# A change to a kernel

A Trainium2 kernel in raw Bass. Each change is traced through the code before it is run; then its result is given, and at the end why.

## The inputs

From the reference program:

~~~python
D_MODEL = 1024
BATCH = 1
SEQ = 256
DEPTH = 2
HEAD_DIM = 64
N_HEADS = D_MODEL // HEAD_DIM
SB_HEADS = N_HEADS // 4
DIL_HEADS = N_HEADS - SB_HEADS
DIL_PATTERNS = ((128, 1), (512, 4), (2048, 16))
DIL_GROUP_HEADS = DIL_HEADS // len(DIL_PATTERNS)
OUT_WIDTH = (SB_HEADS + DIL_GROUP_HEADS) * HEAD_DIM
BLOCK = 128
N_BUCKETS = 32
MAX_DISTANCE = 2048
D_FF = 2816
RWKV_HEAD = 64
RWKV_HEADS = D_MODEL // RWKV_HEAD
D_DECAY_LORA = 64
D_AAA_LORA = 64
D_GATE_LORA = 160
NORM_EPS = 1e-6
GN_EPS = 64e-5
NEG_INF = -1e30
N_EVEN = (DEPTH + 1) // 2
N_ODD = DEPTH // 2
D_PLE = 256
D_POOL = 512
D_CONV = D_MODEL - D_POOL
POOL_WINDOWS = (2, 4, 8, 16)
N_POOL_GROUPS = len(POOL_WINDOWS)
POOL_GROUP_DIM = D_POOL // N_POOL_GROUPS
CONV_WIDTH = 31
D_IN_PROJ = D_POOL + 2 * D_CONV
D_FF_DENSE = 2816
N_EXPERTS = 8
TOP_K = 2
D_FF_EXPERT = 3584
N_DENSE = (DEPTH + 1) // 2
N_MOE = DEPTH // 2
DEEPNORM_ALPHA = (2.0 * DEPTH) ** 0.25
DEEPNORM_BETA = (8.0 * DEPTH) ** -0.25
def setup_inputs(seed=0):
    out = dict(first_inputs(seed))
    for name, value in second_inputs(seed + 1).items():
        if name != "x":
            out[name + "_2"] = value
    return out
def setup_inputs(seed=0):
    import zlib
    import numpy as np
    out = dict(_drawn_inputs(seed))
    spreads = {}
    factors = {'attn_q_norm': 7.901,
     'attn_k_norm': 7.716,
     'rw_w1': 8.0,
     'rw_w2': 8.0,
     'rw_a2': 2.903,
     'rw_kk': 80.579,
     'rw_lnx_b': 8.0,
     'pool_scale_2': 23.347,
     'conv_b_2': 6.582,
     'conv_ln_g_2': 27.573,
     'conv_ln_b_2': 29.994}
    for name, (base, spread) in spreads.items():
        noise = np.random.default_rng([zlib.crc32(name.encode()), seed]).standard_normal(out[name].shape)
        drawn = base * np.exp(spread * noise) if base else spread * noise
        out[name] = __import__('jax').numpy.asarray(drawn.astype(out[name].dtype))
    for name, factor in factors.items():
        out[name] = (out[name] * factor).astype(out[name].dtype)
    return out
~~~

## The kernel

This version passes the check below. Parts that the changes do not touch are left out, as marked.

~~~python
from contextlib import ExitStack
import numpy as np
# ... lines 3 to 8 stand in the diff
P = 128
D = 1024
T = 256
KT = D // P
TT = T // P
D_FF = 2816
D_FF_EXPERT = 3584
N_EXPERTS = 8
CHUNK = 256
UNIT = KT * CHUNK
HEAD = 64
# ... lines 20 to 22 left out
N_GROUPS = len(DIL_PATTERNS)
GROUP_HEADS = DIL_HEADS // N_GROUPS
# ... lines 25 to 31 left out
PAD_CONV = CONV_WIDTH - 1
# ... lines 33 to 39 stand in the diff
    ("rw_kk", KT), ("rw_ka", KT), ("rw_rk", KT), ("rw_lnx_g", KT), ("rw_lnx_b", KT),
    ("attn_q_norm", 1), ("attn_k_norm", 1), ("pool_scale_2", 8), ("conv_w_2", 2 * CONV_WIDTH * 4),
# ... lines 42 to 44 left out
PARAM_AT = {}
# ... lines 46 to 53 left out
CONST_AT = {}
# ... lines 55 to 58 left out
N_LOGIT = P + 2 * P
def constant_arrays():
    row, col = np.arange(P)[:, None], np.arange(P)[None, :]
    c = np.zeros((P, N_CONST), np.float32)
    def put(name, value):
        at = CONST_AT[name]
# ... lines 65 to 76 left out
    before = (row < col).astype(np.float32)
# ... lines 78 to 88 left out
    upto = (same & (row <= col)).astype(np.float32)
# ... lines 90 to 99 left out
    return {"consts": c, "stick_mask": stick, "dilated_mask": dil, "rwkv_masks": rw,
            "inverse_count": np.ascontiguousarray(count), "expert_rows": pick.reshape(N_EXPERTS, -1)}
def bucket_of_distance():
# ... lines 103 to 108 stand in the diff
    def wait(self, *tokens):
        for token in tokens:
            if token is None:
                continue
            semaphore, value = token
            if self.waited.get(id(semaphore), 0) < value:
                self.waited[id(semaphore)] = value
                self.handle.wait_ge(semaphore, value)
    def counts(self, instruction):
        instruction.then_inc(self.semaphore, 1)
        self.count += 1
# ... lines 120 to 139 stand in the diff
        mean = sb("mean", T)
        bank = [ctx.enter_context(nc.psum_tensor(f"bank{i}", [P, 512], F32)) for i in range(8)]
        pe = Engine(nc.tensor, sem("pe_done"))
        dve = Engine(nc.vector, sem("dve_done"))
# ... lines 144 to 150 stand in the diff
        def load_small(engine, dst, src):
# ... lines 152 to 166 stand in the diff
            at = CONST_AT[name]
            return const[:, at:at + dict(CONSTS)[name]]
        ident, ones, head_ones, later = con("ident"), con("ones"), con("head_ones"), con("later")
        def blk(tile, k, w=T):
            return tile[:, k * w:(k + 1) * w]
        free = [None] * 8
        turn = [0]
        def next_bank():
            turn[0] += 1
            i = 4 + turn[0] % 4
            pe.wait(free[i])
            return i
        def mm(dst, lhsT, rhs, start, stop, shared=False):
            return nc.tensor.matmul(dst, lhsT, rhs, start=start, stop=stop, skip_group_check=shared)
        params_in = load_small(act, param[:, :], dram["params"])
        consts_in = load_small(act, const[:, :], dram["consts"])
        x_in = load_small(act, x[:, :], dram["x"])
# ... lines 184 to 190 stand in the diff
                if square:
                    act.wait(source_tokens[k], state["sq_read"])
                    token = act.counts(nc.scalar.activation(blk(sq, k), blk(source, k), ACT.Square))
                    pe.wait(token)
                    piece = blk(sq, k)
                else:
                    pe.wait(source_tokens[k])
                    piece = blk(source, k)
# ... lines 199 to 203 left out
        def reciprocal_std(b, done, n, eps):
            act.wait(done, dve.now())
            t = act.counts(nc.scalar.activation(std[:, :], bank[b][:, 0:T], ACT.Sqrt, bias=con(eps), scale=1.0 / n))
# ... lines 207 to 219 stand in the diff
            t = act.counts(nc.scalar.mul(mean[:, :], bank[b][:, 0:T], 1.0 / (n_k * P)))
            free[b] = t
            dve.wait(t)
            centred = [dve.counts(nc.vector.tensor_tensor(blk(z, k), blk(z, k), mean[:, :], ALU.subtract))
                       for k in range(n_k)]
            b, done = feature_mean(centred, z, n_k, ones, True)
# ... lines 226 to 299 stand in the diff
            for c in range(KT):
                dve.wait(done[c // 2])
                t = dve.counts(nc.vector.scalar_tensor_tensor(
                    blk(x, c), bank[c // 2][:, (c % 2) * T:(c % 2 + 1) * T], scale, blk(x, c),
                    ALU.mult, ALU.add))
# ... lines 305 to 314 stand in the diff
                             blk(src, k), k == 0, k == KT - 1)
# ... lines 316 to 321 stand in the diff
            bias = arena[:, 3 * A:3 * A + GROUP_HEADS * N_GROUPS * N_LOGIT]
            at = 3 * A + GROUP_HEADS * N_GROUPS * N_LOGIT
            dmask = arena[:, at:at + N_GROUPS * N_LOGIT]
            at += N_GROUPS * N_LOGIT
            smask = arena[:, at:at + N_LOGIT]
# ... lines 327 to 333 stand in the diff
            smask_in = load_small(act, smask, dram["stick_mask"])
# ... lines 335 to 340 left out
            def to_sbuf(tile, block, b, done):
                act.wait(done)
                t = act.counts(nc.scalar.copy(tile[:, block * T:(block + 2) * T], bank[b][:, :]))
# ... lines 344 to 364 stand in the diff
                i = norm_at[0] % 2
# ... lines 366 to 368 left out
                dve.wait(token, norm_read[i])
                piece = blk(tile, block)
# ... lines 371 to 375 left out
                act.wait(done, dve.now())
                t = act.counts(nc.scalar.activation(s_s, bank[b][:, 0:T], ACT.Sqrt, bias=con("eps_rms"),
                                                    scale=1.0 / HEAD))
# ... lines 379 to 381 left out
                dve.wait(t)
# ... lines 383 to 399 stand in the diff
            for i in range(3):
# ... lines 401 to 406 left out
            merged_tokens = []
            for h in range(SB_HEADS):
                rows = slice(HEAD * (h % 2), HEAD * (h % 2) + HEAD)
# ... lines 410 to 459 left out
            for j in range(GROUP_HEADS):
# ... lines 461 to 532 left out
                act.wait(done)
# ... lines 534 to 551 stand in the diff
            A = KT * T
            r, kx, v, ld, a, g = (arena[:, i * A:(i + 1) * A] for i in range(6))
# ... lines 554 to 560 stand in the diff
            xx3 = xx.rearrange("p (k t) -> p k t", k=KT)
            dve.wait(*h_tokens)
            dve.wait(pe.now(), act.now())
# ... lines 564 to 567 left out
            def mixed(which, i):
                dve.wait(xm_read[i])
                return [dve.counts(nc.vector.scalar_tensor_tensor(
                    blk(xm[i], k), blk(xx, k), col("rw_mix", which * KT + k), blk(xn, k), ALU.mult, ALU.add))
# ... lines 572 to 578 stand in the diff
                xm_read[i] = done
# ... lines 580 to 588 left out
            n_in, w_in = take("lora_in", 0, P, 2 * KT * HEAD)
            n_out, w_out = take("lora_out", 0, HEAD, 2 * D)
            lt = {}
            for i, (tokens, src, func) in enumerate(((tok_w, xm[1], ACT.Tanh), (tok_a, xm[0], ACT.Copy))):
                b = next_bank()
                for k in range(KT):
                    pe.wait(tokens[k])
# ... lines 596 to 605 left out
            for i, (dst, offset) in enumerate(((ld, "rw_w0"), (a, "rw_a0"))):
                pe.wait(lt[i])
                for c in range(0, KT, 2):
# ... lines 609 to 615 left out
                    for j in range(2):
                        t = act.counts(nc.scalar.activation(blk(dst, c + j), bank[b][:, j * T:(j + 1) * T],
                                                            ACT.Sigmoid, bias=col(offset, c + j), scale=1.0))
# ... lines 619 to 625 stand in the diff
            n, w = take("gate_out", 0)
            pe.wait(t)
            for c in range(0, KT, 2):
# ... lines 629 to 636 left out
                t = act.counts(nc.scalar.copy(g[:, c * T:(c + 2) * T], bank[b][:, :]))
# ... lines 638 to 648 stand in the diff
                     ("Ti", T), ("TiT", T), ("X", T), ("Xs", P), ("U", P), ("S", P), ("WC", 4)]
            assert sum(n for name, n in names if name not in elsewhere) <= slot_cols
            final = [None] * KT
            def pair(kt, slot):
                at = 6 * A + slot * slot_cols
# ... lines 654 to 688 left out
                act.wait(dve.now())
# ... lines 690 to 697 left out
                pe.wait(dve.now(), free[b1])
# ... lines 699 to 881 left out
            while queue or running:
                for slot in range(2):
                    if slot not in running and queue:
                        running[slot] = pair(queue.pop(0), slot)
                    if slot in running and next(running[slot], "end") == "end":
                        del running[slot]
# ... lines 888 to 894 stand in the diff
                                                           bank[b][:, j * T:(j + 1) * T], ALU.add))
                    tokens.append(t)
                free[b] = t
            return tokens
        def pool_conv_mixer(layer, x_tokens):
            A = KT * T
            UP = T + PAD_POOL
            VP = T + PAD_CONV
            at = [0]
            def piece(n):
                at[0] += n
                return arena[:, at[0] - n:at[0]]
            up, s_a, s_b = piece(4 * UP), piece(4 * UP), piece(4 * UP)
            vp, val = piece(4 * VP), piece(4 * T)
            y = piece(4 * T)
            cat = piece(A)
# ... lines 911 to 913 left out
            gate = piece(4 * T)
            act.wait(pe.now(), dve.now(), pool.now())
# ... lines 916 to 918 left out
            pool.wait(pe.now(), dve.now(), act.now())
# ... lines 920 to 935 stand in the diff
                dve.wait(t, t_val)
                for j in range(2):
                    g = 2 * u + j
# ... lines 939 to 945 stand in the diff
# ... lines 946 to 949 left out
            for i, w in enumerate(POOL_WINDOWS):
                half = w // 2
                dst = spare[i]
# ... lines 953 to 978 left out
            cat_tok = [None] * KT
            pe.wait(t)
            for u in range(2):
                b = next_bank()
                for j in range(2):
                    g = 2 * u + j
                    ins = mm(bank[b][:, j * T:(j + 1) * T], w[:, g * P:(g + 1) * P], blk(dd, g), True, True)
                done = pe.counts(ins)
# ... lines 987 to 1022 stand in the diff
                    z_tok.append(dve.counts(nc.vector.scalar_tensor_tensor(
# ... lines 1024 to 1026 left out
        def norm_to_x(z, z_tok, gain, bias, layer):
            def finish(k):
                t = dve.counts(nc.vector.scalar_tensor_tensor(blk(z, k), blk(z, k), col(gain, layer * KT + k),
                                                              rstd[:, :], ALU.mult, ALU.mult))
# ... lines 1031 to 1037 stand in the diff
                dve.wait(done[c // 2])
# ... lines 1039 to 1042 left out
        def router(x_tokens):
            A = KT * T
            rows = arena[0:N_EXPERTS, 0:N_EXPERTS * P]
# ... lines 1046 to 1048 left out
            act.wait(pe.now(), dve.now(), pool.now())
# ... lines 1050 to 1053 left out
            for tt in range(TT):
                for k in range(KT):
                    pe.wait(x_tokens[k])
# ... lines 1057 to 1103 left out
        def per_layer_gate(layer, x_tokens):
            A = KT * T
# ... lines 1106 to 1124 stand in the diff
                dve.wait(t, p_done)
# ... lines 1126 to 1128 left out
            dve.wait(t, pe.now())
            return [dve.counts(nc.vector.tensor_tensor(blk(x, k), blk(x, k), blk(prod, k), ALU.add))
                    for k in range(KT)]
        def store(x_tokens):
            nat = arena[:, 0:TT * D]
            act.wait(pe.now(), dve.now(), pool.now())
            for tt in range(TT):
                for half in range(2):
                    b = next_bank()
                    for i in range(4):
                        k = 4 * half + i
                        pe.wait(x_tokens[k])
# ... lines 1141 to 1148 left out
            nc.scalar.dma_start(out.rearrange("(s p) d -> p s d", p=P),
                                nat.rearrange("p (s d) -> p s d", s=TT)).then_inc(out_written, 16)
            act.wait((out_written, 16))
        names1 = ("ffn_w_gate", "ffn_w_up", "ffn_w_down")
        FFN_UNITS = D_FF // CHUNK
# ... lines 1154 to 1193 stand in the diff
    return np.ascontiguousarray(w.transpose(0, 3, 2, 1, 4)).reshape(-1, P, UNIT)
# ... lines 1195 to 1200 left out
def lay_out(inp):
# ... lines 1202 to 1204 left out
    cols = []
# ... lines 1206 to 1221 left out
    d["lora_in"] = np.concatenate([k_tiles(inp["rw_w1"]), k_tiles(inp["rw_a1"])], axis=1)[None]
# ... lines 1223 to 1232 left out
    rows = []
    for j in range(GROUP_HEADS):
        for tile in range(TT):
            dist = tile * P + np.arange(P)[:, None] - np.arange(P * (tile + 1))[None, :]
            at = bucket[np.maximum(dist, 0)]
# ... lines 1238 to 1241 left out
def kernel(**inputs):
# ... lines 1243 to 1245 left out
    nc = bacc.Bacc("TRN2", target_bir_lowering=False, num_devices=1)
# ... lines 1247 to 1252 stand in the diff
~~~

## The check

Each version is built for the chip and then run in the instruction-level simulator with its race detector on. The run must end, and the outputs must be finite and agree with the reference within bounds. A version can fail by a data race, a semaphore race, a deadlock, NaN or inf, wrong values, a read of memory that it has not written, or a refusal by the build. The simulator fills memory that was never written with NaN and refuses most reads of bytes that still belong to an earlier tile.

## Change 1, to the kernel above

~~~diff
--- before.py
+++ after.py
@@ -3,6 +3,7 @@
 import concourse.bass as bass
 from concourse import mybir
 F32 = mybir.dt.float32
+F32R = mybir.dt.float32r
 ALU = mybir.AluOpType
 ACT = mybir.ActivationFunctionType
 AX_X = mybir.AxisListType.X
@@ -33,7 +34,10 @@
 POOL_WINDOWS = (2, 4, 8, 16)
 PAD_POOL = 16
 ALPHA = 4.0 ** 0.25
-RING = 8
+ARENA = 23296
+RAW_SLOTS = 3
+HALVES = 4
+HALF = UNIT // 2
 LEVELS = (2, 4, 8, 16, 32)
 PARAMS = [
     ("ffn_norm", 4 * KT), ("mix_norm", 2 * KT), ("rw_mix", 6 * KT), ("rw_w0", KT), ("rw_a0", KT),
@@ -103,6 +107,42 @@
     d = np.arange(T)
     large = 16 + (np.log(np.maximum(d, 1) / 16.0) / np.log(MAX_DISTANCE / 16.0) * 16).astype(np.int64)
     return np.where(d < 16, d, np.minimum(large, N_BUCKETS - 1))
+def stream_order():
+    order = []
+    def several(name, first, n, split=True):
+        order.extend((name, i, split) for i in range(first, first + n))
+    def ffn(gate, up, down, first, n):
+        for i in range(n + 1):
+            if i < n:
+                order.extend([(gate, first + i, True), (up, first + i, True)])
+            if i > 0:
+                order.append((down, first + i - 1, True))
+    n_ffn, n_expert = D_FF // CHUNK, D_FF_EXPERT // CHUNK
+    ffn("ffn_w_gate", "ffn_w_up", "ffn_w_down", 0, n_ffn)
+    several("attn_w_in", 0, 12)
+    several("attn_w_out", 0, 2)
+    ffn("ffn_w_gate", "ffn_w_up", "ffn_w_down", n_ffn, n_ffn)
+    ffn("ffn_w_gate", "ffn_w_up", "ffn_w_down", 2 * n_ffn, n_ffn)
+    for name in ("rw_wr", "rw_wk", "rw_wv"):
+        several(name, 0, 4, False)
+    for name in ("lora_in", "lora_out", "gate_in", "gate_out"):
+        several(name, 0, 1, False)
+    several("rw_wo", 0, 4, False)
+    ffn("ffn_w_gate", "ffn_w_up", "ffn_w_down", 3 * n_ffn, n_ffn)
+    for layer in range(2):
+        several("w_in_2", 6 * layer + 2, 4)
+        several("w_in_2", 6 * layer, 2)
+        several("pool_w_2", layer, 1, False)
+        several("conv_pw_2", layer, 1)
+        several("w_out_2", 4 * layer, 4)
+        if layer == 0:
+            ffn("dense_w1_2", "dense_w3_2", "dense_w2_2", 0, n_ffn)
+        else:
+            for e in range(N_EXPERTS):
+                ffn("exp_w1_2", "exp_w3_2", "exp_w2_2", e * n_expert, n_expert)
+        several("ple_w_2", layer, 1)
+        several("ple_gate_w_2", 4 * layer, 4)
+    return order
 class Engine:
     def __init__(self, handle, semaphore):
         self.handle, self.semaphore, self.count, self.waited = handle, semaphore, 0, {}
@@ -120,20 +160,22 @@
         return self.semaphore, self.count
     def now(self):
         return (self.semaphore, self.count) if self.count else None
-def kernel_body(nc, dram, out):
+def kernel_body(nc, dram, out, stop=None):
     with ExitStack() as ctx:
-        def sb(name, cols):
-            return ctx.enter_context(nc.sbuf_tensor(name, [P, cols], F32))
+        def sb(name, cols, dtype=F32):
+            return ctx.enter_context(nc.sbuf_tensor(name, [P, cols], dtype))
         def sem(name):
             return ctx.enter_context(nc.semaphore(name))
-        ring = sb("weight_ring", RING * UNIT)
+        raw = sb("raw_weights", RAW_SLOTS * UNIT)
+        w_hi, w_lo = sb("weights_hi", HALVES * HALF, F32R), sb("weights_lo", HALVES * HALF, F32R)
+        s_hi, s_lo = sb("source_hi", KT * T, F32R), sb("source_lo", KT * T, F32R)
+        h_hi, h_lo = sb("hidden_hi", 4 * T, F32R), sb("hidden_lo", 4 * T, F32R)
         x = sb("x_T", KT * T)
         xn = sb("normed_T", KT * T)
         sq = sb("squares", KT * T)
-        arena = sb("arena", 12 * KT * T)
+        arena = sb("arena", ARENA)
         param = sb("params", N_PARAM)
         const = sb("consts", N_CONST)
-        h_buf = sb("hidden", 4 * T)
         act_buf = sb("activated", 4 * T)
         std = sb("std", T)
         rstd = sb("rstd", T)
@@ -144,7 +186,9 @@
         act = Engine(nc.scalar, sem("act_done"))
         pool = Engine(nc.gpsimd, sem("pool_done"))
         sp = Engine(nc.sync, sem("sp_done"))
-        slot_landed = [sem(f"slot_landed{i}") for i in range(RING)]
+        slot_landed = [sem(f"slot_landed{i}") for i in range(RAW_SLOTS)]
+        split_ready = sem("split_ready")
+        split_read = sem("split_read")
         small_landed = sem("small_landed")
         out_written = sem("out_written")
         small_count = [0]
@@ -152,15 +196,67 @@
             engine.handle.dma_start(dst, src).then_inc(small_landed, 16)
             small_count[0] += 16
             return small_landed, small_count[0]
-        units = []
+        stream = stream_order()
+        halves = [(n, s) for n, (_, _, split) in enumerate(stream) if split for s in range(2)]
+        raw_read = [None] * len(stream)
+        position = {"unit": 0, "half": 0, "split": 0, "limit": len(halves)}
+        def landed(n):
+            return slot_landed[n % RAW_SLOTS], 16 * (n // RAW_SLOTS + 1)
         def take(name, i=0, rows=P, cols=UNIT):
-            n = len(units)
-            units.append([dram[name][i, 0:rows, 0:cols], rows, cols, None])
-            pe.wait((slot_landed[n % RING], 16 * (n // RING + 1)))
-            at = (n % RING) * UNIT
-            return n, ring[0:rows, at:at + cols]
+            n = position["unit"]
+            position["unit"] += 1
+            assert stream[n] == (name, i, False), (stream[n], name, i)
+            split_ahead(position["half"] + HALVES, n)
+            pe.wait(landed(n))
+            at = (n % RAW_SLOTS) * UNIT
+            return n, raw[0:rows, at:at + cols]
         def give_back(n, token):
-            units[n][3] = token
+            raw_read[n] = token
+        def split_ahead(upto, current):
+            while position["split"] < min(upto, position["limit"]):
+                j = position["split"]
+                n, part = halves[j]
+                if n > current + RAW_SLOTS - 1:
+                    break
+                src = raw[:, (n % RAW_SLOTS) * UNIT + part * HALF:(n % RAW_SLOTS) * UNIT + (part + 1) * HALF]
+                at = slice((j % HALVES) * HALF, (j % HALVES + 1) * HALF)
+                act.wait(landed(n))
+                if j >= HALVES:
+                    act.wait((split_read, j - HALVES + 1))
+                t = act.counts(nc.scalar.copy(w_hi[:, at], src))
+                dve.wait(t)
+                nc.vector.tensor_tensor(w_lo[:, at], src, w_hi[:, at].bitcast(F32), ALU.subtract)\
+                    .then_inc(split_ready, 1)
+                if part == 1:
+                    raw_read[n] = (split_ready, j + 1)
+                position["split"] += 1
+        def take_half(name, i, part):
+            j = position["half"]
+            position["half"] += 1
+            if part == 1:
+                position["unit"] += 1
+            n, p = halves[j]
+            assert (stream[n], p) == ((name, i, True), part), (stream[n], p, name, i, part)
+            split_ahead(j + HALVES, n)
+            pe.wait((split_ready, j + 1))
+            at = slice((j % HALVES) * HALF, (j % HALVES + 1) * HALF)
+            return w_hi[:, at], w_lo[:, at]
+        def half_read(ins):
+            ins.then_inc(split_read, 1)
+            return split_read, position["half"]
+        def mm3(dst, w, at, src, src_at, start, stop, shared, moving_weights=False):
+            for i, (a, b) in enumerate(((0, 0), (0, 1), (1, 0))):
+                lhsT, rhs = (src[b][:, src_at], w[a][:, at]) if moving_weights else (w[a][:, at], src[b][:, src_at])
+                ins = mm(dst, lhsT, rhs, start and i == 0, stop and i == 2, shared)
+            return ins
+        source = (s_hi, s_lo)
+        hidden = (h_hi, h_lo)
+        def split_block(pair, k, piece, token):
+            act.wait(token, state["source_read"] if pair is source else None)
+            t = act.counts(nc.scalar.copy(blk(pair[0], k), piece))
+            dve.wait(t)
+            return dve.counts(nc.vector.tensor_tensor(blk(pair[1], k), piece, blk(pair[0], k).bitcast(F32),
+                                                      ALU.subtract))
         def col(name, i=0, rows=P):
             return param[0:rows, PARAM_AT[name] + i:PARAM_AT[name] + i + 1]
         def con(name):
@@ -184,7 +280,7 @@
         small_in = x_in
         for e in (pe, dve, act, pool):
             e.wait(small_in)
-        state = {"xn_read": None, "sq_read": None}
+        state = {"sq_read": None, "source_read": None}
         def feature_mean(source_tokens, source, n_k, matrix, square):
             b = next_bank()
             for k in range(n_k):
@@ -207,13 +303,16 @@
             free[b] = t
             dve.wait(t)
             return dve.counts(nc.vector.reciprocal(rstd[:, :], std[:, :]))
-        def rms_norm(x_tokens, gain, first):
+        def rms_norm(x_tokens, gain, first, split=True):
             b, done = feature_mean(x_tokens, x, KT, ones, True)
             r = reciprocal_std(b, done, D, "eps_rms")
-            dve.wait(r, state["xn_read"])
-            return [dve.counts(nc.vector.scalar_tensor_tensor(
+            dve.wait(r)
+            tokens = [dve.counts(nc.vector.scalar_tensor_tensor(
                 blk(xn, k), blk(x, k), col(gain, first + k), rstd[:, :], ALU.mult, ALU.mult))
                 for k in range(KT)]
+            if split:
+                tokens = [split_block(source, k, blk(xn, k), tokens[k]) for k in range(KT)]
+            return tokens
         def layer_norm(z, z_tokens, n_k, write):
             b, done = feature_mean(z_tokens, z, n_k, ones, False)
             act.wait(done, dve.now())
@@ -226,74 +325,69 @@
             r = reciprocal_std(b, done, n_k * P, "eps_ln")
             dve.wait(r)
             return [write(k) for k in range(n_k)]
-        def down(n, w, i_h, h_tokens, c_first, c_last):
+        h_read = [None, None]
+        def down(name, i, h_half, h_tokens, first, last):
             done = [None] * 4
-            for c in range(KT):
-                for b in range(2):
-                    pe.wait(h_tokens[b])
-                    if c_first and b == 0 and c % 2 == 0:
+            for b in range(2):
+                w = take_half(name, i, b)
+                pe.wait(h_tokens[b])
+                for c in range(KT):
+                    start = first and b == 0 and c % 2 == 0
+                    if start:
                         pe.wait(free[c // 2])
-                    start = c_first and b == 0 and c % 2 == 0
-                    ins = mm(bank[c // 2][:, (c % 2) * T:(c % 2 + 1) * T],
-                             w[:, b * D + c * P:b * D + (c + 1) * P], blk(h_buf, 2 * i_h + b),
-                             start, c_last and b == 1, True)
-                if c == KT - 1 or (c_last and c % 2):
-                    done[c // 2] = pe.counts(ins)
-            give_back(n, done[3])
+                    at = (2 * h_half + b) * T
+                    ins = mm3(bank[c // 2][:, (c % 2) * T:(c % 2 + 1) * T], w, slice(c * P, (c + 1) * P),
+                              hidden, slice(at, at + T), start, last and b == 1, True)
+                    if last and b == 1 and c % 2 and c < KT - 1:
+                        done[c // 2] = pe.counts(ins)
+                done[3] = half_read(ins)
+            h_read[h_half] = done[3]
             return done
-        h_read = [None, None]
-        def gated_ffn(src, src_tokens, names, first_unit, n_chunks, scale=None, begin=True, end=True):
+        def gated_ffn(src_tokens, names, first_unit, n_chunks, scale=None, begin=True, end=True):
             gate_name, up_name, down_name = names
             waiting = None
-            done = None
             for i in range(n_chunks):
-                half = i % 2
-                bs = [4 + 2 * half, 5 + 2 * half]
+                side = i % 2
+                bs = [4 + 2 * side, 5 + 2 * side]
+                both = [None, None]
                 for part, name in ((0, gate_name), (1, up_name)):
-                    n, w = take(name, first_unit + i)
-                    for b in range(2):
-                        if part == 0:
-                            pe.wait(free[bs[b]])
-                        for k in range(KT):
-                            pe.wait(src_tokens[k])
-                            ins = mm(bank[bs[b]][:, part * T:(part + 1) * T],
-                                     w[:, k * CHUNK + b * P:k * CHUNK + (b + 1) * P], blk(src, k),
-                                     k == 0, k == KT - 1)
-                        if part == 1:
-                            token = pe.counts(ins)
-                            if b == 0:
-                                first_done = token
-                            else:
-                                both_done = (first_done, token)
-                    give_back(n, None)
-                    last_n = n
-                    if part == 0:
-                        gate_n = n
-                give_back(gate_n, both_done[1])
-                give_back(last_n, both_done[1])
+                    for s in range(2):
+                        w = take_half(name, first_unit + i, s)
+                        for b in range(2):
+                            if part == 0 and s == 0:
+                                pe.wait(free[bs[b]])
+                            for k4 in range(KT // 2):
+                                k = s * KT // 2 + k4
+                                pe.wait(src_tokens[k])
+                                ins = mm3(bank[bs[b]][:, part * T:(part + 1) * T], w,
+                                          slice(k4 * CHUNK + b * P, k4 * CHUNK + (b + 1) * P),
+                                          source, slice(k * T, (k + 1) * T), k == 0, k == KT - 1, False)
+                            if part == 1 and s == 1 and b == 0:
+                                both[0] = pe.counts(ins)
+                        token = half_read(ins)
+                both[1] = token
+                state["source_read"] = token
                 h_tokens = []
                 for b in range(2):
-                    j = 2 * half + b
-                    act.wait(both_done[b], dve_read_act[j])
-                    t = act.counts(nc.scalar.activation(blk(act_buf, j), bank[bs[b]][:, 0:T], ACT.Silu))
-                    dve.wait(t, h_read[half])
-                    t = dve.counts(nc.vector.tensor_tensor(blk(h_buf, j), blk(act_buf, j),
-                                                           bank[bs[b]][:, T:2 * T], ALU.mult))
-                    dve_read_act[j] = t
+                    j = 2 * side + b
+                    piece = blk(act_buf, j)
+                    act.wait(both[b], dve_read_act[j])
+                    t = act.counts(nc.scalar.activation(piece, bank[bs[b]][:, 0:T], ACT.Silu))
+                    dve.wait(t)
+                    t = dve.counts(nc.vector.tensor_tensor(piece, piece, bank[bs[b]][:, T:2 * T], ALU.mult))
                     free[bs[b]] = t
                     if scale is not None:
                         dve.wait(t)
-                        t = dve.counts(nc.vector.tensor_tensor(blk(h_buf, j), blk(h_buf, j), scale, ALU.mult))
+                        t = dve.counts(nc.vector.tensor_tensor(piece, piece, scale, ALU.mult))
+                    act.wait(h_read[side])
+                    t = split_block(hidden, j, piece, t)
+                    dve_read_act[j] = t
                     h_tokens.append(t)
                 if waiting is not None:
-                    n, w = take(down_name, first_unit + i - 1)
-                    done = down(n, w, (i - 1) % 2, waiting, begin and i == 1, False)
-                    h_read[(i - 1) % 2] = done[3]
+                    done = down(down_name, first_unit + i - 1, (i - 1) % 2, waiting, begin and i == 1, False)
                 waiting = h_tokens
-            n, w = take(down_name, first_unit + n_chunks - 1)
-            done = down(n, w, (n_chunks - 1) % 2, waiting, begin and n_chunks == 1, end)
-            h_read[(n_chunks - 1) % 2] = done[3]
-            return done
+            return down(down_name, first_unit + n_chunks - 1, (n_chunks - 1) % 2, waiting,
+                        begin and n_chunks == 1, end)
         dve_read_act = [None] * 4
         def add_residual(done, scale, base=None, dst=None):
             tokens = []
@@ -305,10 +399,10 @@
                 free[c // 2] = t
                 tokens.append(t)
             return tokens
-        def project_T(name, i, src, src_tokens, n_blocks=2):
+        def project_raw(name, i, src, src_tokens):
             n, w = take(name, i)
             b = next_bank()
-            for j in range(n_blocks):
+            for j in range(2):
                 for k in range(KT):
                     pe.wait(src_tokens[k])
                     ins = mm(bank[b][:, j * T:(j + 1) * T], w[:, k * CHUNK + j * P:k * CHUNK + (j + 1) * P],
@@ -316,6 +410,37 @@
             done = pe.counts(ins)
             give_back(n, done)
             return b, done
+        def project_T(name, i, src_tokens, tokens_first=False):
+            b = next_bank()
+            for s in range(2):
+                w = take_half(name, i, s)
+                for j in range(2):
+                    for k4 in range(KT // 2):
+                        k = s * KT // 2 + k4
+                        pe.wait(src_tokens[k])
+                        at = slice(k4 * CHUNK + j * P, k4 * CHUNK + (j + 1) * P)
+                        src_at = slice(k * T, (k + 1) * T)
+                        if tokens_first:
+                            at = slice(k4 * CHUNK, (k4 + 1) * CHUNK)
+                            src_at = slice(k * T + j * P, k * T + (j + 1) * P)
+                        ins = mm3(bank[b][:, j * T:(j + 1) * T], w, at, source, src_at,
+                                  k == 0 and j == 0, k == KT - 1, True, tokens_first)
+                done = half_read(ins)
+            state["source_read"] = done
+            return b, done
+        def row_product(name, i, pair, first_block, tokens, first, last):
+            for s in range(2):
+                w = take_half(name, i, s)
+                pe.wait(tokens[s])
+                for c in range(KT):
+                    start = first and s == 0 and c % 2 == 0
+                    if start:
+                        pe.wait(free[c // 2])
+                    at = (first_block + s) * T
+                    ins = mm3(bank[c // 2][:, (c % 2) * T:(c % 2 + 1) * T], w, slice(c * P, (c + 1) * P),
+                              pair, slice(at, at + T), start, last and s == 1, True)
+                done = half_read(ins)
+            return done
         def attention(src_tokens, x_tokens):
             A = KT * T
             Q, K, V = arena[:, 0:A], arena[:, A:2 * A], arena[:, 2 * A:3 * A]
@@ -327,7 +452,7 @@
             at += N_LOGIT
             merged = arena[:, at:at + 4 * T]
             at += 4 * T
-            work = arena[:, at:12 * A]
+            work = arena[:, at:ARENA]
             act.wait(pe.now(), dve.now(), pool.now())
             bias_in = load_small(act, bias, dram["rel_bias"])
             dmask_in = load_small(act, dmask, dram["dilated_mask"])
@@ -344,21 +469,12 @@
                 free[b] = t
                 return t
             def v_unit(i, block):
-                n, w = take("attn_w_in", i)
-                b = next_bank()
-                for tt in range(TT):
-                    for k in range(KT):
-                        pe.wait(src_tokens[k])
-                        ins = mm(bank[b][:, tt * T:(tt + 1) * T], xn[:, k * T + tt * P:k * T + (tt + 1) * P],
-                                 w[:, k * CHUNK:(k + 1) * CHUNK], k == 0, k == KT - 1)
-                done = pe.counts(ins)
-                give_back(n, done)
+                b, done = project_T("attn_w_in", i, src_tokens, True)
                 act.wait(done)
                 for tt in range(TT):
                     t = act.counts(nc.scalar.copy(V[:, tt * D + block * T:tt * D + (block + 1) * T],
                                                   bank[b][:, tt * T:(tt + 1) * T]))
                 free[b] = t
-                state["xn_read"] = done
                 return t
             norm_at = [0]
             def head_norm(tile, block, token, gain):
@@ -383,17 +499,17 @@
                 return dve.counts(nc.vector.scalar_tensor_tensor(piece, piece, col(gain), s_r,
                                                                  ALU.mult, ALU.mult))
             norm_read = [None, None]
-            b, done = project_T("attn_w_in", 0, xn, src_tokens)
+            b, done = project_T("attn_w_in", 0, src_tokens)
             sq_ready = to_sbuf(Q, 0, b, done)
-            b, done = project_T("attn_w_in", 1, xn, src_tokens)
+            b, done = project_T("attn_w_in", 1, src_tokens)
             sk_ready = to_sbuf(K, 0, b, done)
             sv_ready = v_unit(2, 0)
             raw = {}
             for i in range(3):
-                b, done = project_T("attn_w_in", 3 + i, xn, src_tokens)
+                b, done = project_T("attn_w_in", 3 + i, src_tokens)
                 raw["q", i] = to_sbuf(Q, 2 + 2 * i, b, done)
             for i in range(3):
-                b, done = project_T("attn_w_in", 6 + i, xn, src_tokens)
+                b, done = project_T("attn_w_in", 6 + i, src_tokens)
                 raw["k", i] = to_sbuf(K, 2 + 2 * i, b, done)
                 for j in range(2):
                     ready["q", 2 * i + j] = head_norm(Q, 2 + 2 * i + j, raw["q", i], "attn_q_norm")
@@ -534,18 +650,10 @@
                 t = act.counts(nc.scalar.copy(merged[rows, block * T:(block + 1) * T], o_bank[rows, 0:T]))
                 free[ob] = t
                 merged_tokens.append(t)
+            m_tok = [split_block(source, k, blk(merged, k), merged_tokens[2 * k + 1]) for k in range(4)]
             for u in range(2):
-                n, w = take("attn_w_out", u)
-                pe.wait(*merged_tokens[4 * u:4 * u + 4])
-                pe.wait(*free[0:4])
-                for c in range(KT):
-                    for i in range(2):
-                        start = u == 0 and i == 0 and c % 2 == 0
-                        ins = mm(bank[c // 2][:, (c % 2) * T:(c % 2 + 1) * T],
-                                 w[:, i * D + c * P:i * D + (c + 1) * P], blk(merged, 2 * u + i),
-                                 start, u == 1 and i == 1, True)
-                done = pe.counts(ins)
-                give_back(n, done)
+                done = row_product("attn_w_out", u, source, 2 * u, m_tok[2 * u:2 * u + 2], u == 0, u == 1)
+            state["source_read"] = done
             return add_residual([done] * 4, 1.0)
         dil_read = [None, None]
         def rwkv(h_tokens):
@@ -554,7 +662,7 @@
             xx = arena[:, 6 * A:7 * A]
             xm = [arena[:, 7 * A:8 * A], arena[:, 8 * A:9 * A]]
             lora = arena[:, 9 * A:9 * A + 4 * T]
-            masks = arena[:, 12 * A - 11 * P:12 * A]
+            masks = arena[:, ARENA - 11 * P:ARENA]
             act.wait(pe.now(), dve.now(), pool.now())
             masks_in = load_small(act, masks, dram["rwkv_masks"])
             h3 = xn[:, :].rearrange("p (k t) -> p k t", k=KT)
@@ -572,7 +680,7 @@
                     for k in range(KT)]
             def full(name, i, tokens, dst):
                 for u in range(4):
-                    b, done = project_T(name, u, xm[i], tokens)
+                    b, done = project_raw(name, u, xm[i], tokens)
                     act.wait(done)
                     t = act.counts(nc.scalar.copy(dst[:, 2 * u * T:(2 * u + 2) * T], bank[b][:, :]))
                     free[b] = t
@@ -619,7 +727,7 @@
                     free[b] = t
             give_back(n_out, done)
             da_ready = t
-            b, done = project_T("gate_in", 0, xm[1], tok_g)
+            b, done = project_raw("gate_in", 0, xm[1], tok_g)
             act.wait(done)
             t = act.counts(nc.scalar.activation(lora[:, 2 * T:4 * T], bank[b][:, :], ACT.Sigmoid))
             free[b] = t
@@ -638,11 +746,10 @@
                 free[b] = t
             give_back(n, done)
             g_ready = t
-            state["xn_read"] = pe.now()
             for e in (pe, dve, act, pool):
                 e.wait(pe.now(), dve.now(), act.now(), pool.now(), masks_in)
             y_out = r
-            slot_cols = (12 * A - 11 * P - 6 * A) // 2
+            slot_cols = (ARENA - 11 * P - 6 * A) // 2
             elsewhere = {"Ti": (xn, 0), "TiT": (xn, T), "X": (xn, 2 * T), "BH": (xn, 3 * T), "sc": (sq, 0)}
             names = [("kk", T), ("tmp", T), ("bonus", T), ("cum", T), ("grow", T), ("ar", 2 * T), ("bt", T),
                      ("kt", T), ("hat", T), ("BH", T), ("KH", T), ("VN", T), ("sc", 4 * T), ("lev", 5 * T),
@@ -888,7 +995,7 @@
             act.wait(pe.now(), dve.now(), pool.now())
             tokens = []
             for u in range(4):
-                b, done = project_T("rw_wo", u, y_out, final)
+                b, done = project_raw("rw_wo", u, y_out, final)
                 for j in range(2):
                     dve.wait(done)
                     t = dve.counts(nc.vector.tensor_tensor(blk(x, 2 * u + j), blk(x, 2 * u + j),
@@ -920,16 +1027,15 @@
             for q in (up3, a3, b3):
                 zeroed = pool.counts(nc.gpsimd.memset(q[:, :, 0:PAD_POOL], 0.0))
             zeroed = pool.counts(nc.gpsimd.memset(vp3[:, :, 0:PAD_CONV], 0.0))
-            src = x
             w_in = "w_in_2"
             for u in range(2):
-                b, done = project_T(w_in, 6 * layer + 2 + u, src, x_tokens)
+                b, done = project_T(w_in, 6 * layer + 2 + u, x_tokens)
                 act.wait(done)
                 t_val = act.counts(nc.scalar.copy(val[:, 2 * u * T:(2 * u + 2) * T], bank[b][:, :]))
                 free[b] = t_val
             v_tok = []
             for u in range(2):
-                b, done = project_T(w_in, 6 * layer + 4 + u, src, x_tokens)
+                b, done = project_T(w_in, 6 * layer + 4 + u, x_tokens)
                 act.wait(done)
                 t = act.counts(nc.scalar.activation(gate[:, 2 * u * T:(2 * u + 2) * T], bank[b][:, :], ACT.Sigmoid))
                 free[b] = t
@@ -939,7 +1045,7 @@
                     v_tok.append(dve.counts(nc.vector.tensor_tensor(vp3[:, g, PAD_CONV:VP], blk(val, g), blk(gate, g),
                                                                     ALU.mult)))
             for u in range(2):
-                b, done = project_T(w_in, 6 * layer + u, src, x_tokens)
+                b, done = project_T(w_in, 6 * layer + u, x_tokens)
                 act.wait(done, zeroed)
                 t = act.counts(nc.scalar.copy(up3[:, 2 * u:2 * u + 2, PAD_POOL:UP],
                                               bank[b][:, :].rearrange("p (g t) -> p g t", g=2)))
@@ -987,36 +1093,38 @@
                 act.wait(done)
                 for j in range(2):
                     g = 2 * u + j
-                    cat_tok[g] = act.counts(nc.scalar.activation(blk(cat, g), bank[b][:, j * T:(j + 1) * T], ACT.Copy,
-                                                                 scale=col("pool_scale_2", layer * 4 + g)))
-                free[b] = cat_tok[g]
+                    t = act.counts(nc.scalar.activation(blk(cat, g), bank[b][:, j * T:(j + 1) * T], ACT.Copy,
+                                                        scale=col("pool_scale_2", layer * 4 + g)))
+                    cat_tok[g] = split_block(source, g, blk(cat, g), t)
+                free[b] = t
             give_back(n, done)
             def finish(g):
                 t = dve.counts(nc.vector.scalar_tensor_tensor(blk(y, g), blk(y, g),
                                                               col("conv_ln_g_2", layer * 4 + g), rstd[:, :],
                                                               ALU.mult, ALU.mult))
                 act.wait(t)
-                return act.counts(nc.scalar.activation(blk(y, g), blk(y, g), ACT.Silu,
-                                                       bias=col("conv_ln_b_2", layer * 4 + g), scale=1.0))
+                t = act.counts(nc.scalar.activation(blk(y, g), blk(y, g), ACT.Silu,
+                                                    bias=col("conv_ln_b_2", layer * 4 + g), scale=1.0))
+                return split_block(source, 4 + g, blk(y, g), t)
             y_tok = layer_norm(y, y_tok, 4, finish)
-            n, w = take("conv_pw_2", layer)
-            for u in range(2):
-                b = next_bank()
-                for j in range(2):
-                    c = 2 * u + j
-                    for k in range(4):
+            bs = [next_bank(), next_bank()]
+            for half in range(2):
+                w = take_half("conv_pw_2", layer, half)
+                for c in range(4):
+                    for k2 in range(2):
+                        k = 2 * half + k2
                         pe.wait(y_tok[k])
-                        ins = mm(bank[b][:, j * T:(j + 1) * T], w[:, k * 512 + c * P:k * 512 + (c + 1) * P],
-                                 blk(y, k), k == 0, k == 3)
-                done = pe.counts(ins)
-                act.wait(done)
-                cat_tok[4 + 2 * u] = cat_tok[5 + 2 * u] = act.counts(
-                    nc.scalar.copy(cat[:, (4 + 2 * u) * T:(6 + 2 * u) * T], bank[b][:, :]))
-                free[b] = cat_tok[4 + 2 * u]
-            give_back(n, done)
+                        at = k2 * 512 + c * P
+                        ins = mm3(bank[bs[c // 2]][:, (c % 2) * T:(c % 2 + 1) * T], w, slice(at, at + P), source,
+                                  slice((4 + k) * T, (5 + k) * T), k == 0 and c % 2 == 0, k == 3, True)
+                done = half_read(ins)
+            state["source_read"] = done
+            for c in range(4):
+                t = split_block(source, 4 + c, bank[bs[c // 2]][:, (c % 2) * T:(c % 2 + 1) * T], done)
+                cat_tok[4 + c] = free[bs[c // 2]] = t
             z_tok = []
             for u in range(4):
-                b, done = project_T("w_out_2", 4 * layer + u, cat, cat_tok)
+                b, done = project_T("w_out_2", 4 * layer + u, cat_tok)
                 dve.wait(done)
                 for j in range(2):
                     c = 2 * u + j
@@ -1031,7 +1139,9 @@
                 act.wait(t)
                 return act.counts(nc.scalar.activation(blk(x, k), blk(z, k), ACT.Identity,
                                                        bias=col(bias, layer * KT + k), scale=1.0))
-            return layer_norm(z, z_tok, KT, finish)
+            return split_x(layer_norm(z, z_tok, KT, finish))
+        def split_x(tokens):
+            return [split_block(source, k, blk(x, k), tokens[k]) for k in range(KT)]
         def deep_residual(done, z):
             z_tok = []
             for c in range(KT):
@@ -1106,19 +1216,13 @@
             pT, gate, prod = arena[:, 0:2 * T], arena[:, A:2 * A], arena[:, 2 * A:3 * A]
             act.wait(pe.now(), dve.now(), pool.now())
             p_in = load_small(act, pT, dram["p_2"][layer])
-            n, w = take("ple_w_2", layer)
-            pe.wait(p_in)
-            pe_tok = []
-            pe.wait(*free[0:4])
-            for c in range(KT):
-                for i in range(2):
-                    ins = mm(bank[c // 2][:, (c % 2) * T:(c % 2 + 1) * T], w[:, i * D + c * P:i * D + (c + 1) * P],
-                             blk(pT, i), i == 0, i == 1)
-            p_done = pe.counts(ins)
-            give_back(n, p_done)
+            act.wait(h_read[0], h_read[1])
+            p_tok = [split_block(hidden, i, blk(pT, i), p_in) for i in range(2)]
+            p_done = row_product("ple_w_2", layer, hidden, 0, p_tok, True, True)
+            h_read[0] = p_done
             prods = []
             for u in range(4):
-                b, done = project_T("ple_gate_w_2", 4 * layer + u, x, x_tokens)
+                b, done = project_T("ple_gate_w_2", 4 * layer + u, x_tokens)
                 act.wait(done)
                 t = act.counts(nc.scalar.activation(gate[:, 2 * u * T:(2 * u + 2) * T], bank[b][:, :], ACT.Sigmoid))
                 free[b] = t
@@ -1154,40 +1258,56 @@
         EXP_UNITS = D_FF_EXPERT // CHUNK
         def half_ffn(which, tokens):
             n_tok = rms_norm(tokens, "ffn_norm", which * KT)
-            done = gated_ffn(xn, n_tok, names1, which * FFN_UNITS, FFN_UNITS)
-            state["xn_read"] = done[3]
+            done = gated_ffn(n_tok, names1, which * FFN_UNITS, FFN_UNITS)
             return add_residual(done, 0.5)
         def network():
             tokens = [small_in] * KT
             tokens = half_ffn(0, tokens)
+            if stop == "ffn0":
+                return tokens
             n_tok = rms_norm(tokens, "mix_norm", 0)
             tokens = attention(n_tok, tokens)
+            if stop == "attn":
+                return tokens
             tokens = half_ffn(1, tokens)
             tokens = half_ffn(2, tokens)
-            n_tok = rms_norm(tokens, "mix_norm", KT)
+            if stop == "ffn2":
+                return tokens
+            n_tok = rms_norm(tokens, "mix_norm", KT, False)
             tokens = rwkv(n_tok)
-            tokens = half_ffn(3, tokens)
+            if stop == "rwkv":
+                return tokens
+            tokens = split_x(half_ffn(3, tokens))
             for layer in range(2):
                 z, z_tok = pool_conv_mixer(layer, tokens)
                 tokens = norm_to_x(z, z_tok, "ln1_g_2", "ln1_b_2", layer)
+                if stop == f"mix{layer}":
+                    return tokens
                 z = arena[:, 8 * KT * T:9 * KT * T]
                 if layer == 0:
-                    done = gated_ffn(x, tokens, ("dense_w1_2", "dense_w3_2", "dense_w2_2"), 0, FFN_UNITS)
+                    done = gated_ffn(tokens, ("dense_w1_2", "dense_w3_2", "dense_w2_2"), 0, FFN_UNITS)
                 else:
                     wide = router(tokens)
                     for e in range(N_EXPERTS):
-                        done = gated_ffn(x, tokens, ("exp_w1_2", "exp_w3_2", "exp_w2_2"), e * EXP_UNITS, EXP_UNITS,
+                        done = gated_ffn(tokens, ("exp_w1_2", "exp_w3_2", "exp_w2_2"), e * EXP_UNITS, EXP_UNITS,
                                          blk(wide, e), e == 0, e == N_EXPERTS - 1)
                 z_tok = deep_residual(done, z)
                 tokens = norm_to_x(z, z_tok, "ln2_g_2", "ln2_b_2", layer)
                 tokens = per_layer_gate(layer, tokens)
+                if stop == f"layer{layer}":
+                    return tokens
+                if layer == 0:
+                    tokens = split_x(tokens)
             return tokens
         store(network())
-        for n, (src, rows, cols, _) in enumerate(units):
-            if n >= RING:
-                sp.wait(units[n - RING][3])
-            at = (n % RING) * UNIT
-            nc.sync.dma_start(ring[0:rows, at:at + cols], src).then_inc(slot_landed[n % RING], 16)
+        for n in range(max(position["unit"], halves[position["split"] - 1][0] + 1)):
+            name, i, _ = stream[n]
+            if n >= RAW_SLOTS:
+                sp.wait(raw_read[n - RAW_SLOTS])
+            src = dram[name][i]
+            rows, cols = src.shape
+            at = (n % RAW_SLOTS) * UNIT
+            nc.sync.dma_start(raw[0:rows, at:at + cols], src).then_inc(slot_landed[n % RAW_SLOTS], 16)
 def column_units(w):
     w = np.asarray(w)
     w = w.reshape(-1, KT, P, w.shape[-1] // CHUNK, CHUNK)
@@ -1247,6 +1367,7 @@
     dram = {name: nc.dram_tensor(f"in_{name}", a.shape, mybir.dt.from_np(a.dtype), kind="ExternalInput").ap()
             for name, a in arrays.items()}
     out = nc.dram_tensor("out", (T, D), F32, kind="ExternalOutput").ap()
-    kernel_body(nc, dram, out)
+    kernel_body(nc, dram, out, stop=STOP)
     result = run_bass_kernel_spmd(nc, [{f"in_{name}": a for name, a in arrays.items()}], core_ids=[0])
     return result.results[0]["out"].reshape(1, T, D)
+STOP = None
~~~

### Trace

1. Hunks in order.
 - F32R alias; `ARENA = 23296`, `RAW_SLOTS = 3`, `HALVES = 4`, `HALF = 1024`; `stream_order()` lists every weight unit.
 - `raw` replaces `ring`; `w_hi/w_lo`, `s_hi/s_lo`, `h_hi/h_lo` are new; `h_buf` goes.
 - `split_ready` and `split_read` are new; `take`, `split_ahead`, `take_half`, `half_read`, `mm3`, `split_block` are rewritten or added.
 - `rms_norm`, `down`, `gated_ffn`, `project_T`, `row_product`, attention output, mixer, gate and `network` move to split operands; rwkv uses `project_raw`. The `xn_read` waits go.
 - The SP loop walks the stream over 3 slots.

2. Space. Columns: raw 6144, weights 8192, source 4096, hidden 2048, x/xn/sq 6144, arena 23296, act_buf 1024, std/rstd/mean 768, in all 51712, or 206848 bytes. Against about 208 KiB usable about 6,000 bytes remain, about 1,500 columns for `param` and `const`. Printed parameter entries reach about 410 columns, and `con` shows four matrices plus eps columns. `N_PARAM` and `N_CONST` are partly left out, so the total cannot be formed; nothing printed exceeds the room.

3. Does the smaller arena still hold its tenants? rwkv: `slot_cols` = (23296 − 1408 − 12288)/2 = 4800. The names not in `elsewhere` sum to 1280 + 512 + 768 + 512 + 1280 + 388 = 4740, so the assert passes. `lora` ends at 19456, below the masks at 21888. Attention: `work` runs from 13312 to 23296; its inner layout is left out. `z` ends at 9A = 18432.

4. Raw ring. Unit n lands in slot n % 3. SP waits `raw_read[n - 3]`. For split units this is `(split_ready, j + 1)` of part 1: DVE has read it, after waiting for the ACT copy. Units 0, 1, 2 load freely; unit 3 waits split_ready 2. ACT waits `landed(n)` before the copy, and DVE inherits it through `dve.wait(t)`. One DMA per slot semaphore is in flight, since the next load follows a reader that waited for the last one.

5. Could ACT wait for a half that PE cannot reach? `take_half` with j = 0 splits halves 0 to 3 without a `split_read` wait. At j = 1 half 4 needs split_read ≥ 1, and half 0's matmuls are already emitted. At a middle j, half j + 3 needs split_read ≥ j, all emitted earlier. The break `n > current + RAW_SLOTS - 1` keeps the load of n dependent on unit n − 3 ≤ current − 1, already split or given back. At the last halves `limit` stops the loop. Every wait points backward in emission order, so no cycle forms.

6. Unsplit units in between: while `w_in` unit m is current, conv unit m + 2 may be split; its load needs unit m − 1. At `take("pool_w_2")`, unit m + 3 is allowed and needs unit m, whose split is emitted. `lora_in` and `lora_out` are held together; `gate_in` reuses the slot of the last `rw_wv`, so two held units fit in three slots.

7. Semaphore counts: each `take_half` is followed by exactly one `half_read`, in `down`, `gated_ffn`, `project_T`, `row_product` and conv. No instruction gets both `pe.counts` and `half_read`: `down` excludes c = 7, and `both[0]` marks b = 0 while the half ends at b = 1. PE matmuls complete in program order, as the Trainium skill's TensorE page states, so a split_read value means all earlier halves were read.

8. `pe.now()` no longer counts those matmuls. Does a barrier built on it lose cover? `mm3` reads only w, source and hidden, never the arena, x, xn or sq. Source is protected by `state["source_read"]`, hidden by `h_read`, and banks by `done` tokens. The barrier loses nothing it needed.

9. Source reuse. In the mixer, pool outputs go to blocks 0 to 3 after `source_read` of the last `w_in`; conv inputs go to blocks 4 to 7 under the same token; conv sets `source_read = done` before those blocks are rewritten. `merged` is split after the last projection. `norm_to_x` splits x after the last `w_out` or FFN read. In `per_layer_gate`, `act.wait(h_read[0], h_read[1])` precedes the hidden writes.

10. Hidden: for chunk i, `act.wait(h_read[side])` refers to down i − 2, emitted in trip i − 1; `act_buf` is held by `dve_read_act[j]`, now the DVE subtract. The removed `xn_read`: the only split-path readers of xn are ACT and DVE, joined by `dve.wait(t)`. After rwkv, `r` comes from a PE result behind all PE reads of xn.

11. Accumulation bits. `down`: b = 0, c = 0 starts and clears bank 0; c = 1 finds its bits clear and overwrites; b = 1 adds. `mm3` starts only at i = 0. `gated_ffn`: gate columns finish before up's k = 0 start clears the bank's bits, and the gate data stays. `project_T` starts at k = 0, j = 0 only; conv starts at even c only. All sums have three terms: hi·hi, hi·lo, lo·hi; the dropped lo·lo is small.

12. Layouts: half s of a column unit holds k = 4s to 4s + 3 at `k4 * CHUNK`; row units put b at one half; conv places two k of 512 columns per half. `tokens_first` gives a [128, 256] output from a 128-column stationary piece. All shapes match. F32R tiles are written by ACT and DVE in their own dtype, and the subtract reads them as F32.

13. PSUM in conv's last loop. `split_block(source, 4 + c, bank[bs[c // 2]]...)` has ACT copy c = 0, then DVE subtract c = 0 from the same bank. ACT's copy for c = 1 waits only `done`, already met, so ACT and DVE can both read bank `bs[0]`; c = 3 and c = 2 repeat it. Bytes are disjoint and both accesses are reads, so no value hazard exists. The Trainium skill's PSUM page, though, counts concurrent reads by two engines in one bank and quadrant as a collision on the chip. Whether the race detector flags read against read is not shown. This stays an open risk.

14. Stream order against use: w_in 2 to 5 then 0, 1; pool, conv, w_out; ple then gates; attention 0 to 11. All match the printed calls; the left-out rwkv and attention v calls would raise an assert otherwise. The SP loop's `dram[name][i]` is two-dimensional for the shapes printed.

15. Weighing: no deadlock, missing wait or wrong accumulation follows from the printed lines. The riskiest new access is the pair of reads in step 13, ahead of the tight SBUF total; the overwrite of `w_hi` is closed by `act.wait((split_read, j - HALVES + 1))`. The forecast is a pass, with a bank conflict as the likeliest failure.

Verdict before the run: it passes the check (chance of passing: 59 in 100).

### Result

The version failed with a data race.

~~~text
PsumBankConflict: PSUM bank conflict (core 0): DVE READ(bank4) and the earlier Activation READ(bank4) both use PSUM bank 4, partitions 0-31, and nothing orders them: the earlier instruction is Activation instruction #944 and engine DVE is only synchronized with Activation instructions through #943.
Prior Instruction I-15043 : ACT TensorCopy out=[dt.float32r@source_hi_set+1280:[[2048, 128], [1, 256]]] in=[dt.float32@bank4_set+256:[[512, 128], [1, 256]]]  update:S[act_done]++1
Current Instruction I-15042 : DVE TensorTensor wait:S[act_done]>=935 out=[dt.float32r@source_lo_set+1024:[[2048, 128], [1, 256]]] in=[dt.float32@bank4_set:[[512, 128], [1, 256]], dt.float32@source_hi_set+1024:[[2048, 128], [1, 256]]] op=AluOpType.subtract  update:S[dve_done]++1
~~~

## Trying a fix

Step 13 found this fault. Activation instruction #944 copies `bank4` columns from 256 into `source_hi` block 5 (c = 1); the DVE subtract reads `bank4` from column 0 for block 4 (c = 0) and is ordered only after #943. Each copy must wait for the preceding subtract.

~~~diff
--- before.py
+++ after.py
@@ -1119,7 +1119,7 @@
                                   slice((4 + k) * T, (5 + k) * T), k == 0 and c % 2 == 0, k == 3, True)
                 done = half_read(ins)
-            state["source_read"] = done
+            state["source_read"] = t = done
             for c in range(4):
-                t = split_block(source, 4 + c, bank[bs[c // 2]][:, (c % 2) * T:(c % 2 + 1) * T], done)
+                t = split_block(source, 4 + c, bank[bs[c // 2]][:, (c % 2) * T:(c % 2 + 1) * T], t)
                 cat_tok[4 + c] = free[bs[c // 2]] = t
             z_tok = []
~~~

The first ACT copy still waits for `done`. Every later copy waits for the DVE subtract of the block before it, so the two engines alternate on both banks. Each wait names an already emitted instruction, so no cycle forms, and no memory or count is added. The other printed `split_block` calls read SBUF. The remaining risk is a fault later in the mixer, router or gate, or the reduced precision reaching expert selection. Chance of passing: 83 in 100.

The patched version passed the check.

The run confirms the cause: with the waits in place, the unordered pair and the data race are gone; the patched version was not run on a chip. The patch cures the fault but adds one wait more than it needs. "Each copy must wait for the preceding subtract" is too strong: at c = 2 the bank changes to `bs[1]`, so only c = 1 and c = 3 need it. The overlap of that copy with the c = 1 subtract is given up. The split itself stays.

## Why change 1 failed

The deciding rule is that two engines may not access one PSUM bank and quadrant unordered, even as reads of disjoint columns; the Trainium skill's PSUM page states it. Before the change only ACT read this bank in the conv tail, in one copy of the whole bank after the matmuls, so no second engine's read could meet it. On a chip harm depends on the reads overlapping in time, which is likely here: the page gives `PSUM_COLLISION`, status 1004 and mostly wrong data for colliding reads.

The trace in hindsight. Step 13 found the exact pair and its missing order, then played it down: "Bytes are disjoint and both accesses are reads, so no value hazard exists." The PSUM page that the step cites says that colliding readers mostly get wrong data, on disjoint columns too, so that sentence is false.

Its other ground, "Whether the race detector flags read against read is not shown", assumed that the check might be laxer than the chip. The waits of the c = 1 copy are both `done`, and `bs[c // 2]` is the same for c = 0 and 1, so the conflict could be read from the code before the run.

Step 15 then wrote that no missing wait follows from the printed lines, although step 13 had named one, and forecast a pass. Step 5's "Every wait points backward in emission order" is also false: the waits on `landed(n)` name loads that the SP loop emits after everything else. Its conclusion stands, because each load waits only for the release of unit n − 3, which does not depend on the waiting instruction. The sums of steps 2 and 3, 51712 and 4740 columns, hold. The patched version passed with only this order added, so no second fault showed in the check.

To carry over. When a change adds a second engine's access to a PSUM bank and quadrant inside a loop whose trips share them, check that each engine's next access there is ordered after the other engine's previous one; disjoint columns and read-only access do not excuse it.
